# A change to a kernel

A Trainium2 kernel in raw Bass. Each change is traced through the code before it is run; then its result is given, and at the end why.

## The inputs

From the reference program:

~~~python
D_MODEL = 2048
BATCH = 1
SEQ = 256
DEPTH = 1
GRID_W = 64
CTX_LEN = 256
EPS = 1e-6
MLA_HEADS = 8
MLA_NOPE = 128
MLA_ROPE = 64
MLA_V = 128
MLA_Q_RANK = 512
MLA_KV_RANK = 512
MLA_SCALE = (MLA_NOPE + MLA_ROPE) ** -0.5
ROPE_BASE = 10000.0
NA_HEADS = 4
NA_HEAD_DIM = 128
NA_KH = 8
NA_KW = 16
NA_SCALE = NA_HEAD_DIM ** -0.5
FN_GROUPS = 4
FN_CH = 128
MLA_WIDTH = MLA_HEADS * MLA_V
NA_WIDTH = NA_HEADS * NA_HEAD_DIM
FN_WIDTH = FN_GROUPS * FN_CH
MIX_WIDTH = MLA_WIDTH + NA_WIDTH + FN_WIDTH
IN_SPLITS = (MLA_Q_RANK, MLA_KV_RANK, MLA_ROPE, NA_WIDTH, NA_WIDTH, NA_WIDTH, FN_WIDTH)
IN_COLS = sum(IN_SPLITS)
D_FF = 5632
CONV_W = 3
Q_BLOCK = 128
HEAD_DIM = 64
A_Q_HEADS = 16
A_KV_HEADS = 4
A_GROUP = A_Q_HEADS // A_KV_HEADS
WINDOW = 128
B_HEADS = 16
BLOCK = 128
D_FF_2 = ((8 * D_MODEL // 3 + 255) // 256) * 256
A_Q_W = A_Q_HEADS * HEAD_DIM
A_KV_W = A_KV_HEADS * HEAD_DIM
B_W = B_HEADS * HEAD_DIM
IN_WIDTH = sum(IN_SPLITS_2)
_drawn_inputs = setup_inputs
def setup_inputs(seed=0):
    out = dict(first_inputs(seed))
    for name, value in second_inputs(seed + 1).items():
        if name != "x":
            out[name + "_2"] = value
    return out
def setup_inputs(seed=0):
    import zlib
    import numpy as np
    out = dict(_drawn_inputs(seed))
    spreads = {}
    factors = {'g_attn': 7.577,
     'g_ffn': 3.292,
     'g_q': 8.0,
     'g_kv': 8.0,
     'na_rpb': 8.0,
     'conv_b': 4.058,
     'norm_mix_g_2': 5.144,
     'sink_logits_2': 17.777,
     'norm_ffn_g_2': 4.065,
     'norm_final_g_2': 7.653}
    for name, (base, spread) in spreads.items():
        noise = np.random.default_rng([zlib.crc32(name.encode()), seed]).standard_normal(out[name].shape)
        drawn = base * np.exp(spread * noise) if base else spread * noise
        out[name] = __import__('jax').numpy.asarray(drawn.astype(out[name].dtype))
    for name, factor in factors.items():
        out[name] = (out[name] * factor).astype(out[name].dtype)
    return out
~~~

## The kernel

This version passes the check below. Parts that the changes do not touch are left out, as marked.

~~~python
from contextlib import ExitStack
import numpy as np
import concourse.bass as bass
from concourse import mybir
F32 = mybir.dt.float32
F32R = mybir.dt.float32r
ALU = mybir.AluOpType
ACT = mybir.ActivationFunctionType
AX_X = mybir.AxisListType.X
P = 128
D = 2048
T = 256
KT = D // P
FF = 5632
FT = FF // P
R = 4
LEAD = R
CH = 1024
GW = 512
CPG = KT // 2
EPS = 1e-6
BIG = 1e30
MLA_H, NOPE, ROPE, VD, RANK = 8, 128, 64, 128, 512
RT = RANK // P
MLA_SCALE = (NOPE + ROPE) ** -0.5
NA_H, NA_ROWS, GRID_W, NA_KH, NA_KW = 4, 4, 64, 8, 16
NA_SCALE = 128 ** -0.5
FN_G = 4
HEADS = MLA_H + NA_H
# ... lines 30 to 32 left out
VEC = {}
def _vec(name, n):
    VEC[name] = (VEC["_n"] if "_n" in VEC else 0, n)
    VEC["_n"] = VEC[name][0] + n
for _name, _n in (("c", KT), ("c_ctx", KT), ("b_mod", 6 * KT), ("g_attn", KT), ("g_ffn", KT),
                  ("g_q", RT), ("g_kv", RT), ("conv_w", 3 * 2 * FT), ("conv_b", 2 * FT),
                  ("g_final", KT), ("g_mix2", KT), ("g_ffn2", KT), ("g_final2", KT),
# ... lines 40 to 46 stand in the diff
          ("bra", 4, 4), ("brb", 4, 4), ("out2", 4, CPG), ("up2", 22, CPG), ("down2", 4, FT // 2)]
BASE = {}
N_CHUNKS = 0
# ... lines 50 to 58 stand in the diff
               ("out", 16), ("up", 88), ("down", 16), ("qa", 8), ("kva", 2), ("qkb", 16),
               ("gates", 32), ("bra", 16), ("brb", 16), ("out2", 16), ("up2", 88), ("down2", 16)):
# ... lines 61 to 64 left out
for _s, _n in (("vn", 4), ("f", 2), ("ukv", 16), ("kva", 2), ("vb", 4)):
# ... lines 66 to 69 left out
for _i, (_s, _n) in enumerate((("x", KT), ("ctx", KT), ("cq", RT), ("ckv", RT), ("ckvc", RT),
                               ("ffn", KT), ("fin", KT), ("mix2", KT), ("ffn2", KT), ("fin2", KT))):
    NORM[_s] = (_t, _t // 2, _i, _n)
    _t += _n
def plus(base, it, per):
    return base if it is None else it * per + base
def host_tables():
# ... lines 77 to 88 left out
    rope = np.zeros((P, 2 * T + P), f)
    for s in range(2):
# ... lines 91 to 97 stand in the diff
    c = np.arange(P)
    angc = 2 * np.pi * ((c[:, None] * c[None, :]) % P) / P
# ... lines 100 to 103 left out
    col = np.arange(GRID_W)[None, :]
# ... lines 105 to 113 left out
def two_blocks(nc, xT, ctxT, vecs_d, w_mod, w_in, w_uq, w_ukv, rpb, w_fnet, w_out, w_up, w_down,
               w_in2, w_bra, w_brb, w_out2, w_up2, w_down2,
               base_tab, rope_tab, dft_tab, na_mask, stick_tab, dist_tab, outT):
    ctx = ExitStack()
    with ctx:
        def sem(name):
            return ctx.enter_context(nc.semaphore(name))
        top = [-(-nc.sbuf_base // 32) * 32]
        def place(name, shape, dt=F32, at=None):
            size = 4 * int(np.prod(shape[1:]))
            if at is None:
                at = top[0]
                top[0] += -(-size // 32) * 32
            assert at + size <= nc.sbuf_usable_end, (name, at + size - nc.sbuf_usable_end)
            return nc.alloc_sbuf_tensor_at(name, shape, dt, offset=at), at
        raw, _ = place("raw", [P, R, CH])
        hi, _ = place("hi", [P, R, CH], F32R)
        lo, _ = place("lo", [P, R, CH], F32R)
# ... lines 132 to 142 stand in the diff
        small, _ = place("small", [P, 8 * 24])
        rope, rope_at = place("rope", [P, 2 * T + P])
        cos, sin, rot = rope[:, 0:T], rope[:, T:2 * T], rope[:, 2 * T:2 * T + P]
        reg = top[0]
# ... lines 147 to 152 stand in the diff
        kre, _ = place("kre", [P, 2, T], at=reg + 68 * K1)
        kro, _ = place("kro", [P, 2, T], at=reg + 70 * K1)
        qn, _ = place("qn", [P, NA_H, T], at=reg + 72 * K1)
        kn, _ = place("kn", [P, NA_H, 2, T], at=reg + 76 * K1)
        vn, _ = place("vn", [P, 4, GW], at=reg + 84 * K1)
        f_sb, _ = place("f_sb", [P, 2, GW], at=reg + 92 * K1)
        ctx_x, _ = place("ctx_x", [P, KT, T], at=reg + 76 * K1)
        dft, _ = place("dft", [P, 4 * T + 2 * P], at=reg)
        wfn, _ = place("wfn", [P, FN_G, P], at=reg + 5 * K1)
        uv, _ = place("uv", [P, FN_G, 2 * T], at=reg + 7 * K1)
        spec, _ = place("spec", [P, FN_G, T], at=reg + 15 * K1)
        knope, _ = place("knope", [P, MLA_H, 2, T], at=reg)
        v_sb, _ = place("v_sb", [P, 4, MLA_H * VD], at=reg + 16 * K1)
        qnope, _ = place("qnope", [P, MLA_H, T], at=reg + 32 * K1)
        qrope, _ = place("qrope", [P, MLA_H // 2, T], at=reg + 40 * K1)
# ... lines 168 to 173 stand in the diff
        qa, _ = place("qa", [P, PAIRS, T], at=reg)
        ka, _ = place("ka", [P, 2, T], at=reg + 8 * K1)
        va, _ = place("va", [P, 2, A_KV * HD], at=reg + 10 * K1)
        qkb, _ = place("qkb", [P, 2 * PAIRS, T], at=reg + 12 * K1)
        vb, _ = place("vb", [P, 2, B_H * HD], at=reg + 28 * K1)
        gates, _ = place("gates", [P, 2 * KT, T], at=reg + 36 * K1)
        W3 = 3 * P
        sa, _ = place("sa", [P, 2, 2, W3], at=reg + 68 * K1)
        saT, _ = place("saT", [P, 2, 2, W3], at=reg + 74 * K1)
        sp_, _ = place("sp_", [P, 2, 2, W3], at=reg + 80 * K1)
        zb, _ = place("zb", [P, 3, 2, W3], at=reg + 86 * K1)
        lnb, _ = place("lnb", [P, 2, W3], at=tmp_at)
        dist, _ = place("dist", [P, 2 * P], at=tmp_at + 3 * K1)
        stick, _ = place("stick", [P, 4 * P], at=rope_at)
        pair2, _ = place("pair2", [P, KT, 2, T], F32R, reg)
        ps = ctx.enter_context(nc.psum_tensor("ps", [P, 8, 512], F32))
        def vec(name, i=0, n=1, it=None, per=0):
            o = VEC[name][0] + i
            if it is None:
                return vecs[:, o:o + n]
            return vecs[:, bass.ds(it * per + o, n)]
# ... lines 195 to 202 stand in the diff
        zeroed = sem("zeroed")
        turned, rope_mul, roped = sem("turned"), sem("rope_mul"), sem("roped")
        uv_done, uv_copied, spec_done, spec_copied, fn_done = (sem("uv_done"), sem("uv_copied"), sem("spec_done"),
                                                              sem("spec_copied"), sem("fn_done"))
        o_hi, o_lo = sem("o_hi"), sem("o_lo")
        scores, biased, maxed, negmax = sem("scores"), sem("biased"), sem("maxed"), sem("negmax")
        exps, recips, probs = sem("exps"), sem("recips"), sem("probs")
        flipped, flips_copied, mixed = sem("flipped"), sem("flips_copied"), sem("mixed")
        bias_masked = sem("bias_masked")
        resid = sem("resid")
        centre, sides, silu_done, prod = sem("centre"), sem("sides"), sem("silu_done"), sem("prod")
        hid_hi, hid_lo = sem("hid_hi"), sem("hid_lo")
        tmp_read, qb_scaled, gated, merged = (sem("tmp_read"), sem("qb_scaled"),
                                                         sem("gated"), sem("merged"))
        m_hi, m_lo = sem("m_hi"), sem("m_lo")
        sw_scores, sw_biased, sw_max, sw_neg = sem("sw_scores"), sem("sw_biased"), sem("sw_max"), sem("sw_neg")
        sw_exps, sw_sum, sw_probs, sw_flip, sw_flipc = (sem("sw_exps"), sem("sw_sum"), sem("sw_probs"),
                                                       sem("sw_flip"), sem("sw_flipc"))
        sb_z, sb_zb, sb_ln, sb_sp, sb_suffix, sb_d, sb_a = (sem("sb_z"), sem("sb_zb"), sem("sb_ln"), sem("sb_sp"),
                                                           sem("sb_suffix"), sem("sb_d"), sem("sb_a"))
        sb_step = sem("sb_step")
# ... lines 224 to 242 stand in the diff
                ds = [d.rearrange("p (k j n) -> p k j n", j=2, n=ROPE) for d in ds]
                return [[d[:, :, j] for d in ds] + [src] for j in range(2)]
            if BASE["uq"] <= c < BASE["ukv"]:
                n = 2 * 2 * (NOPE + ROPE)
                src = r[:, 0:n].rearrange("p (k m n) -> p k m n", k=2, m=2)
                ds = [d[:, 0:n].rearrange("p (k n) -> p k n", k=2) for d in ds]
# ... lines 249 to 251 left out
            if BASE["qa"] <= c < BASE["kva"]:
                return [[d[:, k * GW:(k + 1) * GW].rearrange("p (i a d) -> p i a d", i=4, a=2) for d in ds]
                        + [r[:, k * GW:(k + 1) * GW].rearrange("p (a i d) -> p i a d", i=4, a=2)] for k in range(2)]
# ... lines 255 to 261 stand in the diff
                    m = e.activation(h, r, ACT.Copy)
                m.then_inc(hi_ready, 1)
        def split_lo(e, a, b, it=None, per=0):
            for c in range(a, min(b, N_CHUNKS)):
                e.wait_ge(hi_ready, plus(c + 1, it, per))
# ... lines 267 to 272 stand in the diff
                e.wait_ge(lo_ready, plus(c + 1, it, per))
                for k in range(kpc):
                    kt = ch * kpc + k
                    if need is not None:
                        need(kt)
                    last = jobs(kt, split_view(hi, c, kpc, w)[:, k], split_view(lo, c, kpc, w)[:, k],
                                kt == 0, kt == n_chunks * kpc - 1)
                last.then_inc(weights_used, 1)
# ... lines 281 to 288 left out
        def tokens(e, out, whi, wlo, act, tt, first, last):
# ... lines 290 to 292 left out
            return e.matmul(out, ahi, whi, start=False, stop=last)
        @block.sync
# ... lines 295 to 317 stand in the diff
                    stream(w_in, stage, col, kts=8, n=ROPE, chunks=2)
                else:
# ... lines 320 to 359 left out
        def _(e):
            e.dma_start(base[:], base_tab).then_inc(s_tabs, 16)
# ... lines 362 to 364 left out
            e.wait_ge(weights_used, BASE["f"])
            e.dma_start(dft[:], dft_tab).then_inc(s_dft, 16)
            e.dma_start(wfn[:], w_fnet.rearrange("g c d -> c g d")).then_inc(s_dft, 16)
            e.wait_ge(weights_used, BASE["out"])
            e.dma_start(tmp[:, 3, 0:GRID_W], na_mask).then_inc(s_dft, 16)
            for r in range(NA_ROWS):
# ... lines 371 to 376 stand in the diff
            t0, s0, idx, n = NORM[name]
            if name not in ("x", "ctx"):
                e.wait_ge(norm_lo, sum(NORM[q][3] for q in PAIRED if NORM[q][2] < idx))
            for s in range(n // 2):
                if s0 + s >= 2:
                    e.wait_ge(sq_used, s0 + s - 1)
                e.activation(tmp[:, 2 * ((s0 + s) % 2):2 * ((s0 + s) % 2) + 2, :], src(2 * s), ACT.Square)\
                    .then_inc(sq_ready, 1)
            e.wait_ge(sq_used, s0 + n // 2)
            if idx >= 1:
                e.wait_ge(rinv_ready, idx)
            e.activation(std[:], ps[:, STAT[name], 0:T], ACT.Sqrt, bias=vec("eps"), scale=1.0 / (n * P))\
                .then_inc(std_ready, 1)
        STAT = {"x": 2, "ctx": 3, "cq": 0, "ckv": 5, "ckvc": 6, "ffn": 0, "fin": 0, "mix2": 1, "ffn2": 0, "fin2": 0}
        def stats(e, name):
            t0, s0, idx, n = NORM[name]
            for s in range(n // 2):
                e.wait_ge(sq_ready, s0 + s + 1)
                for k in range(2):
                    last = e.matmul(ps[:, STAT[name], 0:T], ones, tmp[:, 2 * ((s0 + s) % 2) + k, :],
                                    start=(s == 0 and k == 0), stop=(s == n // 2 - 1 and k == 1))
                last.then_inc(sq_used, 1)
        def inv_rms(e, name, slot=0):
            idx = NORM[name][2]
            e.wait_ge(std_ready, idx + 1)
            e.reciprocal(rinv[:, slot, :], std[:]).then_inc(rinv_ready, 1)
            e.wait_ge(rinv_ready, idx + 1)
        def norm_scale(e, name, t, src, g, slot=0, out=None):
# ... lines 405 to 409 left out
        PAIRED = {}
        _n = 0
        for _s in ("x", "ctx", "cq", "ckv", "ckvc", "ffn", "mix2", "ffn2"):
            PAIRED[_s] = _n
            _n += NORM[_s][3]
        def norm_hi_part(e, name, dst, shift=None):
# ... lines 416 to 420 left out
        def norm_lo_part(e, name, t, dst, shift=None):
# ... lines 422 to 428 left out
        def norm_apply(e, name, src, g, dst, shift=None, slot=0, after=None):
# ... lines 430 to 439 left out
        SH1, SC1, GT1, SH2, SC2, GT2 = (KT * i for i in range(6))
        def modv(which, off, t, n=1):
# ... lines 442 to 453 left out
        def sq_src(v):
            return lambda t: v[:, t:t + 2, :]
        RES = {"out": 0, "down": 16, "out2": 32, "down2": 48}
        @block.scalar
        def _(e):
# ... lines 459 to 473 stand in the diff
                        .then_inc(norm_hi, 1)
            def upto(a, stage, n):
# ... lines 476 to 482 stand in the diff
            norm_hi_part(e, "cq", SRC["cq"][2])
            at = upto(at, "kr", 2)
            at = upto(at, "qn", CPG)
            e.wait_ge(sums_ready, SUMS["ckv"] + 8)
# ... lines 487 to 492 left out
            e.wait_ge(weights_used, BASE["vn"] + CPG)
            for tt in range(4):
                e.activation(vn[:, tt, :], ps[:, 4 + tt, :], ACT.Copy).then_inc(rows_copied, 1)
# ... lines 496 to 512 left out
            for i in range(HEADS + 2):
# ... lines 514 to 522 left out
                if i < HEADS:
                    for t in range(2):
# ... lines 525 to 528 left out
                        src = ps[:, 2 * (i % 2) + t, :] if i < MLA_H else prob[:, i % 2, t, :]
                        e.activation(prob[:, i % 2, t, :], src, ACT.Exp, bias=small[:, 24 + n:25 + n],
                                     scale=MLA_SCALE if i < MLA_H else 1.0,
                                     accum_out=small[:, 48 + n:49 + n]).then_inc(exps, 1)
                if i >= 2:
                    h = i - 2
                    e.wait_ge(mixed, h + 1)
                    e.activation(pair[:, h, 0, :], ps[:, 6 + h % 2, 0:T], ACT.Copy).then_inc(o_hi, 1)
# ... lines 537 to 542 stand in the diff
                b = BASE[s_up]
                with e.Fori(0, 11) as j:
                    def tile_acts(group, buf):
                        for m in range(4):
                            e.wait_ge(sums_ready, plus(SUMS[s_up] + 4 * group + m + 1, j, 8))
                            if conv:
                                e.activation(buf[:, m, :], tmp[:, m, :], ACT.Identity,
                                             bias=vec("conv_b", FT * group + m, 1, j, 4),
                                             scale=vec("conv_w", 2 * FT + FT * group + m, 1, j, 4)).then_inc(centre, 1)
# ... lines 552 to 643 left out
            for g in range(4):
                b = BASE["brb"] + g * 4 + LEAD
                split_hi(e, b, b + 4)
                for m in range(4):
                    t = 4 * g + m
                    e.wait_ge(merged, t + 1)
                    e.activation(pair2[:, t, 0, :], gates[:, t, :], ACT.Copy).then_inc(m_hi, 1)
# ... lines 651 to 657 left out
            e.wait_ge(resid, RES["down2"] + 16)
            squares(e, "fin2", sq_src(x))
# ... lines 660 to 690 stand in the diff
            def upto(a, stage, n):
                b = BASE[stage] + n + LEAD
                split_lo(e, a, b)
                return b
# ... lines 695 to 701 stand in the diff
            at = upto(at, "ckv", CPG)
            e.wait_ge(weights_used, BASE["ckv"] + CPG)
# ... lines 704 to 709 left out
            e.wait_ge(weights_used, BASE["kr"] + 2)
# ... lines 711 to 732 left out
            e.wait_ge(weights_used, BASE["kn"] + CPG)
# ... lines 734 to 738 left out
            for g in range(4):
                at = upto(at, "uq", 2 * (g + 1))
                e.wait_ge(weights_used, BASE["uq"] + 2 * (g + 1))
                b = 4 * (g % 2)
# ... lines 743 to 748 stand in the diff
                    e.wait_ge(roped, 4 + 2 * (g - 1))
                e.tensor_tensor(tmp[:, g % 2, :], ps[:, g, 0:T], sin, ALU.mult).then_inc(rope_mul, 1)
                e.tensor_tensor(qrope[:, g, :], qrope[:, g, :], cos, ALU.mult).then_inc(roped, 1)
                e.wait_ge(rope_mul, 3 + g)
                e.wait_ge(roped, 5 + 2 * g)
                e.tensor_tensor(qrope[:, g, :], qrope[:, g, :], tmp[:, g % 2, :], ALU.add).then_inc(roped, 1)
# ... lines 755 to 757 left out
            for g in range(FN_G):
                e.wait_ge(o_hi, g + 1)
                e.tensor_tensor(pair[:, HEADS + g, 1, :], ps[:, 4 + g, 0:T], pair[:, HEADS + g, 0, :].bitcast(F32),
                                ALU.subtract).then_inc(o_lo, 1)
# ... lines 762 to 767 left out
            for i in range(HEADS + 2):
# ... lines 769 to 775 left out
                if i < HEADS:
                    for t in range(2):
# ... lines 778 to 794 left out
                        e.tensor_scalar(small[:, 24 + n:25 + n], small[:, n:n + 1],
                                        -(MLA_SCALE if i < MLA_H else 1.0), None, ALU.mult).then_inc(negmax, 1)
                if i >= 2:
                    h = i - 2
                    e.wait_ge(o_hi, FN_G + h + 1)
                    e.tensor_tensor(pair[:, h, 1, :], ps[:, 6 + h % 2, 0:T], pair[:, h, 0, :].bitcast(F32),
                                    ALU.subtract).then_inc(o_lo, 1)
                if i < HEADS:
                    for t in range(2):
                        n = 2 * i + t
                        e.wait_ge(exps, n + 1)
                        e.reciprocal(small[:, 72 + n:73 + n], small[:, 48 + n:49 + n]).then_inc(recips, 1)
# ... lines 807 to 812 stand in the diff
                    if it is None:
                        xt = x[:, t, :]
# ... lines 815 to 818 left out
                    e.wait_ge(sums_ready, plus(SUMS[stage] + t + 1, it, per_t))
                    e.scalar_tensor_tensor(out=xt, in0=tmp[:, m, :], scalar=1.0 if gv is None else gv, in1=xt,
                                           op0=ALU.mult, op1=ALU.add).then_inc(resid, 1)
            for g in range(4):
                at = upto(at, "out", (g + 1) * CPG)
# ... lines 824 to 830 stand in the diff
            def ffn(s_up, s_down, n_ffn, conv, gt):
                b, u = BASE[s_up], SUMS[s_up]
                with e.Fori(0, 11) as j:
                    def taps(group, buf, first):
                        for m in range(4):
                            e.wait_ge(centre, plus(4 * group + m + 1, j, 8))
                            e.scalar_tensor_tensor(out=buf[:, m, 1:T], in0=tmp[:, m, 0:T - 1],
                                                   scalar=vec("conv_w", FT * group + m, 1, j, 4),
                                                   in1=buf[:, m, 1:T], op0=ALU.mult, op1=ALU.add).then_inc(sides, 1)
                            e.wait_ge(sides, plus(first + 2 * m + 1, j, 16))
# ... lines 841 to 1001 left out
            with e.Fori(0, 2) as j:
                for g in range(2):
                    split_lo(e, b + LEAD + g * CPG, b + LEAD + (g + 1) * CPG, j, 2 * CPG)
                    e.wait_ge(weights_used, plus(b + (g + 1) * CPG, j, 2 * CPG))
# ... lines 1006 to 1014 left out
            for t in range(KT):
                norm_scale(e, "fin2", t, x[:, t, :], vec("g_final2", t), out=x[:, t, :])
# ... lines 1017 to 1039 stand in the diff
                        for bk, act in zip(banks, acts):
                            r = features(e, bk + m, whi[:, m * P:(m + 1) * P], wlo[:, m * P:(m + 1) * P], act(kt),
                                         first, last)
# ... lines 1043 to 1046 left out
            def pc(kt):
                return ctxpair[:, kt]
# ... lines 1049 to 1055 stand in the diff
            e.wait_ge(sums_ready, SUMS["ckv"] + 8)
            stats(e, "cq")
# ... lines 1058 to 1064 left out
            e.wait_ge(sums_ready, SUMS["kr"] + 2)
# ... lines 1066 to 1082 left out
            e.wait_ge(norm_lo, PAIRED["cq"] + RT)
            e.wait_ge(rows_copied, ROWS["f"] + 2)
            for g in range(4):
                if g >= 2:
                    e.wait_ge(sums_ready, SUMS["uq"] + 3 * (g - 1))
                def uq_jobs(kt, whi, wlo, first, last, b=4 * (g % 2)):
                    for m in range(2):
                        s = slice(m * NOPE, (m + 1) * NOPE)
                        features(e, b + m, whi[:, s], wlo[:, s], cqn[:, kt], first, last)
# ... lines 1092 to 1098 stand in the diff
            for g in range(FN_G):
                for tt in range(2):
# ... lines 1101 to 1115 left out
            for g in range(4):
                if g:
                    e.wait_ge(sums_ready, SUMS["ukv"] + 4 * g)
                    e.wait_ge(rows_copied, ROWS["ukv"] + 4 * g)
                def ukv_jobs(kt, whi, wlo, first, last):
# ... lines 1121 to 1124 left out
                    wv = [w.rearrange("p (m n) -> p m n", m=2)[:, :, NOPE:] for w in (whi, wlo)]
# ... lines 1126 to 1128 left out
                    return r
                group(e, BASE["ukv"] + 2 * g, 2, 2, GW, ukv_jobs)
# ... lines 1131 to 1136 stand in the diff
                    for t in range(2):
                        q, out = slice(t * P, (t + 1) * P), ps[:, 2 * (i % 2) + t, :]
                        if i < MLA_H:
                            e.matmul(out, qnope[:, i, q], knope[:, i].rearrange("p s t -> p (s t)"), start=True,
                                     stop=False)
                            kr = kro if i % 2 else kre
# ... lines 1143 to 1159 left out
                if i >= 2:
# ... lines 1161 to 1164 left out
                    for k in range(4):
                        v = v_sb[:, k, h * VD:(h + 1) * VD] if h < MLA_H else vn[:, k, (h - MLA_H) * P:(h - MLA_H + 1) * P]
# ... lines 1167 to 1178 stand in the diff
                with e.Fori(0, 11) as j:
                    for g in range(2):
                        e.wait_ge(sums_ready, plus(SUMS[s_up] - 4 + 4 * g, j, 8))
                        group(e, BASE[s_up] + g * CPG, CPG, 2, GW, wide([4 * g], [px]), j, 2 * CPG)
                e.wait_ge(hid_lo, 44 * (n_ffn + 1))
                with e.Fori(0, 2) as j:
                    for g in range(2):
                        e.wait_ge(sums_ready, plus(SUMS[s_down] - 4 + 4 * g, j, 8))
# ... lines 1187 to 1315 left out
def lay_out(inputs):
    g = {k: np.asarray(v) for k, v in inputs.items()}
    def cols(v):
        return np.ascontiguousarray(v.reshape(-1, P).T)
    vecs = np.zeros((P, NV), np.float32)
# ... lines 1321 to 1338 left out
    out = dict(
        xT=np.ascontiguousarray(g["x"][0].T), ctxT=np.ascontiguousarray(g["ctx"][0].T), vecs=vecs,
# ... lines 1341 to 1346 left out
def kernel(**inputs):
# ... lines 1348 to 1352 left out
    for name in _ORDER:
        a = np.ascontiguousarray(arrays[name])
        maps[f"in_{name}"] = a
        args.append(nc.dram_tensor(f"in_{name}", a.shape, mybir.dt.from_np(a.dtype), kind="ExternalInput").ap())
    args.append(nc.dram_tensor("outT", (D, T), F32, kind="ExternalOutput").ap())
# ... lines 1358 to 1360 left out
~~~

## The check

Each version is built for the chip and then run in the instruction-level simulator with its race detector on. The run must end, and the outputs must be finite and agree with the reference within bounds. A version can fail by a data race, a semaphore race, a deadlock, NaN or inf, wrong values, a read of memory that it has not written, or a refusal by the build. The simulator fills memory that was never written with NaN and refuses most reads of bytes that still belong to an earlier tile.

## Change 1, to the kernel above

~~~diff
--- before.py
+++ after.py
@@ -40,7 +40,7 @@
                   ("sink", 2 * A_H), ("eps", 1)):
     _vec(_name, _n)
 NV = VEC["_n"]
-STAGES = [("cq", 1, CPG), ("ckv", 1, CPG), ("kr", 1, 2), ("qn", 1, CPG), ("kn", 1, CPG),
+STAGES = [("mod1", 8, CPG), ("cq", 1, CPG), ("ckv", 1, CPG), ("kr", 1, 2), ("qn", 1, CPG), ("kn", 1, CPG),
           ("vn", 1, CPG), ("f", 1, CPG), ("uq", 4, 2), ("ukv", 4, 2), ("out", 4, CPG),
           ("up", 22, CPG), ("down", 4, FT // 2),
           ("qa", 2, CPG), ("kva", 1, CPG), ("qkb", 4, CPG), ("vb", 2, CPG), ("gates", 8, CPG),
@@ -50,9 +50,23 @@
 for _s, _g, _n in STAGES:
     BASE[_s] = N_CHUNKS
     N_CHUNKS += _g * _n
-MOD_G = 6 * D // GW
-MOD_CHUNKS = MOD_G * CPG
-assert MOD_CHUNKS % R == 0
+N_EXTRA = 4 * D // GW * CPG
+EXTRA = {}
+for _s, _k in (("ckv", 2), ("qn", 1), ("kn", 2), ("vn", 2), ("f", 1), ("ukv", 2)):
+    for _i in range(CPG):
+        EXTRA[BASE[_s] + _i] = _k
+ATT_EXTRA = 16
+for _i in range(R, 28):
+    EXTRA[BASE["out"] + _i] = 2 if _i % 3 == 0 else 1
+SEQ = []
+for _c in range(BASE["up"]):
+    SEQ.append(("weights", _c))
+    for _ in range(EXTRA.get(_c, 0) + (ATT_EXTRA if _c == BASE["out"] + R - 1 else 0)):
+        SEQ.append(("extra", sum(q[0] == "extra" for q in SEQ)))
+assert SEQ[-1][0] == "weights" and len(SEQ) == BASE["up"] + N_EXTRA and N_EXTRA % R == 0
+POS = {q: i for i, q in enumerate(SEQ)}
+def position(c):
+    return POS[("weights", c)] if c < BASE["up"] else c + N_EXTRA
 SUMS = {}
 N_SUMS = 0
 for _s, _n in (("cq", 4), ("ckv", 8), ("kr", 2), ("qn", 4), ("kn", 8), ("uq", 12), ("ukv", 16),
@@ -91,7 +105,9 @@
         rope[s * ROPE:(s + 1) * ROPE, 0:T] = np.cos(ang)
         rope[s * ROPE:(s + 1) * ROPE, T:2 * T] = np.sin(ang)
         rope[s * ROPE:(s + 1) * ROPE, 2 * T + s * ROPE:2 * T + (s + 1) * ROPE] = rot
-    base = np.concatenate([np.eye(P, dtype=f), np.ones((P, P), f)], axis=1)
+    pick = np.zeros((P, 2), f)
+    pick[0:4] = np.tile(np.eye(2, dtype=f), (2, 1))
+    base = np.concatenate([np.eye(P, dtype=f), np.ones((P, P), f), pick], axis=1)
     l = np.arange(T)
     angl = 2 * np.pi * ((l[:, None] * l[None, :]) % T) / T
     cl = np.concatenate([np.cos(angl), np.sin(angl)], axis=1)
@@ -132,11 +148,12 @@
         x, _ = place("x", [P, KT, T])
         pair, _ = place("pair", [P, KT, 2, T], F32R)
         tmp, tmp_at = place("tmp", [P, 4, T])
-        base, _ = place("base", [P, 2 * P])
-        ident, ones = base[:, 0:P], base[:, P:2 * P]
+        base, _ = place("base", [P, 2 * P + 2])
+        ident, ones, pick = base[:, 0:P], base[:, P:2 * P], base[0:4, 2 * P:2 * P + 2]
         vecs, _ = place("vecs", [P, NV])
         mod, _ = place("mod", [P, 2, 6 * KT])
         csil, _ = place("csil", [P, KT, 2])
+        csplit, _ = place("csplit", [P, KT, 4], F32R)
         gain, _ = place("gain", [P, 3, KT])
         std, _ = place("std", [P, T])
         rinv, _ = place("rinv", [P, 2, T])
@@ -147,6 +164,7 @@
         K1 = 1024
         ctxpair, _ = place("ctxpair", [P, KT, 2, T], F32R, reg)
         cq, _ = place("cq", [P, RT, T], at=reg + 32 * K1)
+        mrows, _ = place("mrows", [P, 2, GW], at=reg + 32 * K1)
         ckv, _ = place("ckv", [P, RT, 2, T], at=reg + 36 * K1)
         cqn, _ = place("cqn", [P, RT, 2, T], F32R, reg + 44 * K1)
         ckvn, _ = place("ckvn", [P, 2, RT, 2, T], F32R, reg + 52 * K1)
@@ -168,6 +186,7 @@
         prob, _ = place("prob", [P, 2, 2, 2 * T], at=reg + 44 * K1)
         probT, _ = place("probT", [P, 2, 4, T], at=reg + 52 * K1)
         bias, _ = place("bias", [P, NA_H, 2, T], at=reg + 60 * K1)
+        late, _ = place("late", [P, 4, GW], at=reg + 80 * K1)
         hid, _ = place("hid", [P, FT, 2, T], F32R, reg)
         gate, _ = place("gate", [P, 4, T], at=reg + 88 * K1)
         val, _ = place("val", [P, 4, T], at=reg + 92 * K1)
@@ -195,8 +214,10 @@
         landed = [sem(f"landed{i}") for i in range(R)]
         s_x, s_ctx, s_vecs, s_tabs = sem("x_landed"), sem("ctx_landed"), sem("vecs_landed"), sem("tabs_landed")
         s_dft, s_bias, s_stick, s_dist = sem("dft_landed"), sem("bias_landed"), sem("stick_landed"), sem("dist_landed")
-        mod_used, hi_ready, lo_ready, weights_used = sem("mod_used"), sem("hi_ready"), sem("lo_ready"), sem("weights_used")
+        mod_rows, mod_turned, hi_ready, lo_ready, weights_used = sem("mod_rows"), sem("mod_turned"), sem("hi_ready"), sem("lo_ready"), sem("weights_used")
         sums_ready, rows_copied = sem("sums_ready"), sem("rows_copied")
+        csplit_hi, csplit_lo = sem("csplit_hi"), sem("csplit_lo")
+        extra_used, mod_sum, late_mod, x_again = sem("extra_used"), sem("mod_sum"), sem("late_mod"), sem("x_again")
         silu_c, mod_ready, gain_ready = sem("silu_c"), sem("mod_ready"), sem("gain_ready")
         sq_ready, sq_used, std_ready, rinv_ready = sem("sq_ready"), sem("sq_used"), sem("std_ready"), sem("rinv_ready")
         scaled, norm_hi, norm_lo = sem("scaled"), sem("norm_hi"), sem("norm_lo")
@@ -224,19 +245,25 @@
         mixed2, o2_hi, o2_lo = sem("mixed2"), sem("o2_hi"), sem("o2_lo")
         stored = sem("stored")
         block = ctx.enter_context(nc.Block())
-        def load(e, c, dst, src, it=None, per=0):
-            prev = c - R
-            if prev >= MOD_CHUNKS:
-                e.wait_ge(lo_ready, plus(prev - MOD_CHUNKS + 1, it, per))
+        def slot(c):
+            return position(c) % R
+        def load(e, p, dst, src, it=None, per=0):
+            prev = p - R
+            if prev >= len(SEQ):
+                e.wait_ge(lo_ready, plus(prev - N_EXTRA + 1, it, per))
             elif prev >= 0:
-                e.wait_ge(mod_used, plus(prev + 1, it, per))
-            e.dma_start(dst, src).then_inc(landed[c % R], 16)
-        def raw_view(c, k, n):
-            return raw[:, c % R, 0:k * n].rearrange("p (k n) -> p k n", k=k)
+                kind, i = SEQ[prev]
+                if kind == "weights":
+                    e.wait_ge(lo_ready, plus(i + 1, it, per))
+                else:
+                    e.wait_ge(extra_used, 2 * (i + 1))
+            e.dma_start(dst, src).then_inc(landed[p % R], 16)
+        def raw_view(p, k, n):
+            return raw[:, p % R, 0:k * n].rearrange("p (k n) -> p k n", k=k)
         def split_view(part, c, k, n):
             return part[:, c % R, 0:k * n].rearrange("p (k n) -> p k n", k=k)
         def pieces(c, *parts):
-            r = raw[:, c % R, :]
+            r = raw[:, slot(c), :]
             ds = [p[:, c % R, :] for p in parts]
             if BASE["kr"] <= c < BASE["kr"] + 2:
                 src = r[:, 0:CH // 2].rearrange("p (k n) -> p k n", n=ROPE)
@@ -255,7 +282,7 @@
             return [ds + [r]]
         def split_hi(e, a, b, it=None, per=0):
             for c in range(a, min(b, N_CHUNKS)):
-                e.wait_ge(landed[c % R], plus(16 * ((c + MOD_CHUNKS) // R + 1), it, 16 * per // R))
+                e.wait_ge(landed[slot(c)], plus(16 * (position(c) // R + 1), it, 16 * per // R))
                 if c >= R:
                     e.wait_ge(weights_used, plus(c - R + 1, it, per))
                 for h, r in pieces(c, hi):
@@ -267,6 +294,42 @@
                 for l, h, r in pieces(c, lo, hi):
                     m = e.tensor_tensor(l, r, h.bitcast(F32), ALU.subtract)
                 m.then_inc(lo_ready, 1)
+                if EXTRA.get(c, 0):
+                    i = SEQ[position(c) + 1][1]
+                    accumulate(e, i, i + EXTRA[c])
+        def late_acc(i):
+            if i < 12:
+                return x[:, 2 * (i % 8):2 * (i % 8) + 2, :].rearrange("p a t -> p (a t)")
+            return late[:, i - 12, :]
+        def accumulate(e, a, b):
+            for i in range(a, b):
+                p = POS[("extra", i)]
+                e.wait_ge(landed[p % R], 16 * (p // R + 1))
+                acc = late_acc(i // CPG)
+                for k in range(2):
+                    kt = 2 * (i % CPG) + k
+                    w, c = raw_view(p, 2, GW)[:, k, :], csil[:, kt, 0:1]
+                    if kt == 0:
+                        if 8 <= i // CPG < 12:
+                            e.wait_ge(mod_sum, 1)
+                        e.tensor_scalar(acc, w, c, None, ALU.mult).then_inc(extra_used, 1)
+                    else:
+                        e.wait_ge(extra_used, 2 * i + k)
+                        e.scalar_tensor_tensor(out=acc, in0=w, scalar=c, in1=acc, op0=ALU.mult, op1=ALU.add)\
+                            .then_inc(extra_used, 1)
+        def late_sums(e, a, b, bank):
+            e.wait_ge(extra_used, 2 * CPG * b)
+            for i in range(a, b):
+                for m in range(4):
+                    col = 4 * (i - a) + m
+                    r = e.matmul(ps[:, bank, col:col + 1], late_acc(i)[:, m * P:(m + 1) * P], ones[:, 0:1],
+                                 start=True, stop=True)
+            r.then_inc(mod_sum, 1)
+        def late_bias(e, n, a, b, bank):
+            e.wait_ge(mod_sum, n)
+            o = 2 * KT + 4 * a
+            k = 4 * (b - a)
+            e.tensor_tensor(mod[:, 0, o:o + k], ps[:, bank, 0:k], vec("b_mod", o, k), ALU.add).then_inc(late_mod, 1)
         def group(e, c0, n_chunks, kpc, w, jobs, it=None, per=0, need=None):
             for ch in range(n_chunks):
                 c = c0 + ch
@@ -295,23 +358,27 @@
         def _(e):
             e.dma_start(vecs[:], vecs_d).then_inc(s_vecs, 16)
             wm = w_mod.rearrange("(t p) n -> p t n", p=P)
-            for ch in range(CPG):
-                load(e, ch, raw_view(ch, 2, GW), wm[:, 2 * ch:2 * ch + 2, 0:GW])
-                if ch == 1:
+            def extras(p):
+                while p + 1 < len(SEQ) and SEQ[p + 1][0] == "extra":
+                    p += 1
+                    i = SEQ[p][1]
+                    ch, col = i % CPG, 2 * D + i // CPG * GW
+                    load(e, p, raw_view(p, 2, GW), wm[:, 2 * ch:2 * ch + 2, col:col + GW])
+            for c in range(8 * CPG):
+                g, ch = c // CPG, c % CPG
+                col = (D + g * GW) % (2 * D)
+                load(e, c, raw_view(c, 2, GW), wm[:, 2 * ch:2 * ch + 2, col:col + GW])
+                if c == 6:
                     e.dma_start(x[:], xT.rearrange("(t p) n -> p t n", p=P)).then_inc(s_x, 16)
-                if ch == 3:
+                if c == 22:
                     e.dma_start(ctx_x[:], ctxT.rearrange("(t p) n -> p t n", p=P)).then_inc(s_ctx, 16)
-            with e.Fori(1, MOD_G) as g:
-                for ch in range(CPG):
-                    e.wait_ge(mod_used, g * CPG + (ch - R + 1))
-                    e.dma_start(raw_view(ch, 2, GW), wm[:, 2 * ch:2 * ch + 2, bass.ds(g * GW, GW)])\
-                        .then_inc(landed[ch % R], 16)
             def stream(w, stage, col, g=0, it=None, per=0, col_per=0, kts=2, n=GW, chunks=CPG):
                 wv = w.rearrange("(t p) n -> p t n", p=P)
                 for ch in range(chunks):
-                    c = MOD_CHUNKS + BASE[stage] + g * chunks + ch
+                    p = position(BASE[stage] + g * chunks + ch)
                     cols = slice(col, col + n) if it is None else bass.ds(it * col_per + col, n)
-                    load(e, c, raw_view(c, kts, n), wv[:, kts * ch:kts * (ch + 1), cols], it, per)
+                    load(e, p, raw_view(p, kts, n), wv[:, kts * ch:kts * (ch + 1), cols], it, per)
+                    extras(p)
             for stage, col in (("cq", 0), ("ckv", 512), ("kr", 1024), ("qn", 1088), ("kn", 1600), ("vn", 2112),
                                ("f", 2624)):
                 if stage == "kr":
@@ -371,6 +438,8 @@
                 a0 = NA_KH - 1 - r
                 src = rpb[:, :, a0:a0 + NA_ROWS, :].rearrange("w h a c -> w h (a c)")
                 e.dma_start(bias[(r % 2) * GRID_W:(r % 2 + 1) * GRID_W, :, r // 2, :], src).then_inc(s_bias, 16)
+            e.wait_ge(mod_sum, 2)
+            e.dma_start(x[:], xT.rearrange("(t p) n -> p t n", p=P)).then_inc(x_again, 16)
             e.wait_ge(weights_used, BASE["gates"])
             e.dma_start(stick[:], stick_tab).then_inc(s_stick, 16)
         def squares(e, name, src, bank_free=None):
@@ -459,15 +528,25 @@
             e.wait_ge(s_vecs, 16)
             for v, name in enumerate(("c", "c_ctx")):
                 e.activation(csil[:, :, v], vec(name, 0, KT), ACT.Silu).then_inc(silu_c, 1)
-            e.wait_ge(s_x, 16)
-            squares(e, "x", sq_src(x))
-            e.wait_ge(s_ctx, 16)
-            squares(e, "ctx", sq_src(ctx_x))
+            e.wait_ge(silu_c, 2)
+            e.activation(csplit[:, :, 0:2], csil[:], ACT.Copy).then_inc(csplit_hi, 1)
+            split_hi(e, 0, LEAD)
+            for g in range(8):
+                split_hi(e, LEAD + g * CPG, LEAD + (g + 1) * CPG)
+                e.wait_ge(weights_used, (g + 1) * CPG)
+                if g >= 2:
+                    e.wait_ge(mod_turned, g - 1)
+                e.activation(mrows[0:4, g % 2, :], ps[0:4, g % 2, :], ACT.Copy).then_inc(mod_rows, 1)
+                if g == 0:
+                    e.wait_ge(s_x, 16)
+                    squares(e, "x", sq_src(x))
+                if g == 2:
+                    e.wait_ge(s_ctx, 16)
+                    squares(e, "ctx", sq_src(ctx_x))
             norm_hi_part(e, "x", SRC["x"][2], SRC["x"][3])
-            split_hi(e, 0, LEAD)
             e_ctx = NORM["ctx"][0]
             for i in range(CPG):
-                split_hi(e, LEAD + i, LEAD + i + 1)
+                split_hi(e, BASE["cq"] + LEAD + i, BASE["cq"] + LEAD + i + 1)
                 for t in (2 * i, 2 * i + 1):
                     e.wait_ge(scaled, e_ctx + t + 1)
                     e.activation(ctxpair[:, t, 0, :], tmp[:, t % 4, :], ACT.Identity, bias=modv(1, SH1, t))\
@@ -476,7 +555,7 @@
                 b = BASE[stage] + n + LEAD
                 split_hi(e, a, b)
                 return b
-            at = LEAD + CPG
+            at = BASE["cq"] + LEAD + CPG
             at = upto(at, "ckv", CPG)
             e.wait_ge(sums_ready, SUMS["cq"] + 4)
             squares(e, "cq", sq_src(cq))
@@ -537,6 +616,7 @@
             for g in range(4):
                 at = upto(at, "out", (g + 1) * CPG)
             e.wait_ge(resid, RES["out"] + 16)
+            e.wait_ge(mod_sum, 3)
             squares(e, "ffn", sq_src(x))
             norm_hi_part(e, "ffn", SRC["ffn"][2], SRC["ffn"][3])
             def ffn(s_up, s_down, n_ffn, conv):
@@ -660,31 +740,36 @@
         @block.vector
         def _(e):
             e.wait_ge(s_vecs, 16)
-            e.sem_inc(mod_ready, 1)
-            inv_rms(e, "x", 0)
-            inv_rms(e, "ctx", 1)
-            with e.Fori(0, MOD_G // 2) as g:
-                for s in range(2):
-                    e.wait_ge(mod_used, g * (2 * CPG) + (s + 1) * CPG)
-                    v = ps[:, s, 0:8].rearrange("p (m v) -> p v m", v=2)
+            e.wait_ge(csplit_hi, 1)
+            e.tensor_tensor(csplit[:, :, 2:4], csil[:], csplit[:, :, 0:2].bitcast(F32), ALU.subtract)\
+                .then_inc(csplit_lo, 1)
+            split_lo(e, 0, LEAD + 4)
+            for g in range(8):
+                split_lo(e, LEAD + 4 + g * CPG, min(LEAD + 4 + (g + 1) * CPG, BASE["cq"] + LEAD))
+                if g == 1:
+                    inv_rms(e, "x", 0)
+                if g == 3:
+                    inv_rms(e, "ctx", 1)
+                e.wait_ge(mod_turned, g + 1)
+                o = (KT + 4 * g) % (2 * KT)
+                e.tensor_tensor(mod[:, :, o:o + 4], ps[:, 4 + g % 2, 0:8].rearrange("p (m v) -> p v m", v=2),
+                                vec("b_mod", o, 4).unsqueeze(1).to_broadcast([P, 2, 4]), ALU.add)\
+                    .then_inc(mod_ready, 1)
+                if g == 3:
+                    e.wait_ge(mod_ready, 4)
                     for w in range(2):
-                        e.tensor_tensor(mod[:, w, bass.ds(g * 8 + 4 * s, 4)], v[:, w, :],
-                                        vecs[:, bass.ds(g * 8 + VEC["b_mod"][0] + 4 * s, 4)], ALU.add)\
-                            .then_inc(mod_ready, 1)
-            e.wait_ge(mod_ready, 2 * MOD_G + 1)
-            for i, (w, off, gname) in enumerate(((0, SC1, "g_attn"), (1, SC1, "g_attn"), (0, SC2, "g_ffn"))):
-                e.scalar_tensor_tensor(out=gain[:, i, :], in0=mod[:, w, off:off + KT], scalar=1.0,
-                                       in1=vec(gname, 0, KT), op0=ALU.add, op1=ALU.mult).then_inc(gain_ready, 1)
-            e.wait_ge(gain_ready, 3)
+                        e.scalar_tensor_tensor(out=gain[:, w, :], in0=mod[:, w, SC1:SC1 + KT], scalar=1.0,
+                                               in1=vec("g_attn", 0, KT), op0=ALU.add, op1=ALU.mult)\
+                            .then_inc(gain_ready, 1)
+            e.wait_ge(mod_ready, 8)
+            e.wait_ge(gain_ready, 2)
             src, g_, dst, shift = SRC["x"]
             norm_apply(e, "x", src, g_, dst, shift)
-            split_lo(e, 0, LEAD)
             src, g_, dst, shift = SRC["ctx"]
             for i in range(CPG):
-                split_lo(e, LEAD + i, LEAD + i + 1)
+                split_lo(e, BASE["cq"] + LEAD + i, BASE["cq"] + LEAD + i + 1)
                 for t in (2 * i, 2 * i + 1):
-                    if t >= 4:
-                        e.wait_ge(norm_lo, PAIRED["ctx"] + t - 3)
+                    e.wait_ge(norm_lo, PAIRED["ctx"] + t - 3)
                     norm_scale(e, "ctx", t, src(t), g_(t), 1)
                 for t in (2 * i, 2 * i + 1):
                     norm_lo_part(e, "ctx", t, dst, shift)
@@ -695,7 +780,7 @@
             def sum_out(bank, out):
                 e.tensor_reduce(out, ps[:, bank, :].rearrange("p (s t) -> p t s", s=2), AX_X, ALU.add)\
                     .then_inc(sums_ready, 1)
-            at = LEAD + CPG
+            at = BASE["cq"] + LEAD + CPG
             e.wait_ge(weights_used, BASE["cq"] + CPG)
             for m in range(4):
                 sum_out(m, cq[:, m, :])
@@ -743,6 +828,7 @@
                 sum_out(b, qnope[:, 2 * g, :])
                 sum_out(b + 1, qnope[:, 2 * g + 1, :])
                 sum_out(b + 2, qrope[:, g, :])
+            late_bias(e, 1, 0, 8, 3)
             for g in range(4):
                 e.wait_ge(turned, 2 + g)
                 if g >= 2:
@@ -807,6 +893,13 @@
                         e.wait_ge(recips, n + 1)
                         pb = prob[:, i % 2, t, :]
                         e.tensor_scalar(pb, pb, small[:, 72 + n:73 + n], None, ALU.mult).then_inc(probs, 1)
+                if i < 8:
+                    accumulate(e, 80 + 2 * i, 82 + 2 * i)
+            late_bias(e, 2, 8, 12, 2)
+            e.wait_ge(late_mod, 2)
+            e.scalar_tensor_tensor(out=gain[:, 2, :], in0=mod[:, 0, SC2:SC2 + KT], scalar=1.0,
+                                   in1=vec("g_ffn", 0, KT), op0=ALU.add, op1=ALU.mult).then_inc(gain_ready, 1)
+            e.wait_ge(gain_ready, 3)
             def residual(stage, g, gt, it=None, per_t=0, bank=None):
                 for m in range(4):
                     t = 4 * g + m
@@ -824,7 +917,11 @@
                 e.wait_ge(weights_used, BASE["out"] + (g + 1) * CPG)
                 for m in range(4):
                     sum_out(4 * (g % 2) + m, tmp[:, m, :])
+                if g == 0:
+                    e.wait_ge(x_again, 16)
                 residual("out", g, GT1)
+            late_bias(e, 3, 12, 16, 2)
+            e.wait_ge(late_mod, 3)
             e.wait_ge(resid, RES["out"] + 16)
             inv_rms(e, "ffn")
             norm_apply(e, "ffn", *SRC["ffn"])
@@ -1017,23 +1114,30 @@
         @block.tensor
         def _(e):
             e.wait_ge(s_tabs, 32)
-            stats(e, "x")
-            stats(e, "ctx")
-            e.wait_ge(silu_c, 2)
-            with e.Fori(0, MOD_G // 2) as g:
-                for s in range(2):
-                    for ch in range(CPG):
-                        c = s * CPG + ch
-                        e.wait_ge(landed[c % R], g * (16 * 2 * CPG // R) + 16 * (c // R + 1))
-                        if ch == 0:
-                            e.wait_ge(mod_ready, g * 4 + 1)
-                        for k in range(2):
-                            for m in range(4):
-                                last = e.matmul(ps[:, s, 2 * m:2 * m + 2],
-                                                raw_view(c, 2, GW)[:, k, m * P:(m + 1) * P], csil[:, 2 * ch + k, :],
-                                                start=(ch == 0 and k == 0 and m == 0),
-                                                stop=(ch == CPG - 1 and k == 1), skip_group_check=True)
-                        last.then_inc(mod_used, 1)
+            e.wait_ge(csplit_lo, 1)
+            def turn_mod(g):
+                e.wait_ge(mod_rows, g + 1)
+                if g >= 2:
+                    e.wait_ge(mod_ready, g - 1)
+                for m in range(4):
+                    r = e.matmul(ps[:, 4 + g % 2, 2 * m:2 * m + 2], mrows[0:4, g % 2, m * P:(m + 1) * P], pick,
+                                 start=True, stop=True)
+                r.then_inc(mod_turned, 1)
+            for g in range(8):
+                def mod_jobs(kt, whi, wlo, first, last):
+                    e.matmul(ps[0:4, g % 2, :], csplit[:, kt, :], whi, start=first, stop=False)
+                    return e.matmul(ps[0:4, g % 2, :], csplit[:, kt, :], wlo, start=False, stop=last)
+                def between(kt):
+                    if kt == 0 and g >= 2:
+                        e.wait_ge(mod_rows, g - 1)
+                    if kt == 8 and g >= 1:
+                        turn_mod(g - 1)
+                group(e, g * CPG, CPG, 2, GW, mod_jobs, need=between)
+                if g == 0:
+                    stats(e, "x")
+                if g == 2:
+                    stats(e, "ctx")
+            turn_mod(7)
             def wide(banks, acts, n=4):
                 def jobs(kt, whi, wlo, first, last):
                     for m in range(n):
@@ -1049,7 +1153,8 @@
             def normed(name):
                 return lambda kt: e.wait_ge(norm_lo, PAIRED[name] + kt + 1)
             e.wait_ge(std_ready, 2)
-            e.wait_ge(mod_ready, 2 * MOD_G + 1)
+            e.wait_ge(mod_rows, 8)
+            e.wait_ge(mod_ready, 8)
             group(e, BASE["cq"], CPG, 2, GW, wide([0], [px]), need=normed("x"))
             e.wait_ge(sums_ready, SUMS["cq"] + 4)
             group(e, BASE["ckv"], CPG, 2, GW, wide([4, 0], [px, pc]), need=normed("ctx"))
@@ -1092,7 +1197,9 @@
                     s = slice(2 * NOPE, 2 * (NOPE + ROPE))
                     return features(e, b + 2, whi[:, s], wlo[:, s], cqn[:, kt], first, last)
                 group(e, BASE["uq"] + 2 * g, 2, 2, 2 * (NOPE + ROPE), uq_jobs)
+            late_sums(e, 0, 8, 3)
             e.wait_ge(sums_ready, SUMS["uq"] + 12)
+            e.wait_ge(late_mod, 1)
             for g in range(4):
                 e.matmul(ps[:, g, 0:T], rot, qrope[:, g, :], start=True, stop=True).then_inc(turned, 1)
             e.wait_ge(s_dft, 32)
@@ -1131,6 +1238,9 @@
             e.wait_ge(sums_ready, SUMS["ukv"] + 16)
             e.wait_ge(rows_copied, ROWS["ukv"] + 16)
             for i in range(HEADS + 2):
+                if i == HEADS + 1:
+                    e.wait_ge(exps, 2 * HEADS)
+                    late_sums(e, 8, 12, 2)
                 if i < HEADS:
                     if i >= 2:
                         e.wait_ge(exps, 2 * (i - 1))
@@ -1167,12 +1277,15 @@
                         m = e.matmul(ps[:, 6 + h % 2, 0:T], v, probT[:, h % 2, k, :], start=(k == 0), stop=(k == 3))
                     m.then_inc(mixed, 1)
             e.wait_ge(o_lo, FN_G + HEADS)
+            e.wait_ge(late_mod, 2)
             for g in range(4):
                 if g >= 2:
                     e.wait_ge(sums_ready, SUMS["out"] + 4 * (g - 1))
                 group(e, BASE["out"] + g * CPG, CPG, 2, GW, wide([4 * (g % 2)], [px]))
+            late_sums(e, 12, 16, 2)
             e.wait_ge(sums_ready, SUMS["out"] + 16)
             stats(e, "ffn")
+            e.wait_ge(late_mod, 3)
             def ffn(s_up, s_down, n_ffn, name, stat_no):
                 e.wait_ge(std_ready, stat_no)
                 e.wait_ge(norm_lo, PAIRED[name] + KT)
~~~

### Trace

1. The diff in order.
 - STAGES gains `mod1` (8 groups of 8 chunks), so every BASE moves by 64.
 - `EXTRA`, `SEQ`, `POS` and `position` interleave 128 raw-only chunks.
 - `pick` widens `base` to 258 columns. `csplit`, `mrows` (reg+32K) and `late` (reg+80K) are new.
 - Semaphores `mod_rows, mod_turned, csplit_hi/lo, extra_used, mod_sum, late_mod, x_again` are added. `load`, `raw_view`, `pieces` and `split_hi` go by position.
 - `accumulate`, `late_sums` and `late_bias` are new. Sync loads follow SEQ; x is reloaded on `mod_sum` 2.
 - Scalar, vector and tensor get a new modulation prologue (banks 0, 1, 4, 5). Late sums use bank 3 and then bank 2 twice.

2. Counts. `N_EXTRA` = 16*8 = 128. EXTRA gives 16+8+16+16+8+16 = 80, and ATT adds 16. For `out`, i runs 4..27, with eight multiples of 3: 16+16 = 32. The total is 128. The last four entries are weights out+28..31. BASE: cq 64, ckv 72, out 130, up 162, so len(SEQ) is 290. For c = 162, prev = 286 is weights 158, wait 159+per*it; for c = 166, prev = 290 gives 163. The forms agree inside a Fori, and 128 % 4 = 0 keeps slots and landed counts aligned.

3. Raw slot reuse: can a load overwrite an unread extra? Its wait is `extra_used` 2*(i+1), and each extra increments twice. The vector engine handles weights c and then its extras, in SEQ order. Attention takes indices 80..95 and out+4 begins with 96. Closed.

4. Prologue matmul: `csplit[:, kt, :]` has columns hi c, hi ctx, lo c, lo ctx. Output `ps[0:4, g % 2, :]` is one full bank, streamed by hi and lo weights. `pick` adds rows 0+2 and 1+3. Vector column o = (16+4g)%32 matches column (D+512g)%2D: g=0 gives 16, g=4 gives 0, g=7 gives 12. `pick` comes with the base DMA, and the tensor waits `s_tabs` 32. In `turn_mod` each start=True clears the bank's bits, not its data, as the Trainium skill's PSUM page states; every column is one closed matmul, so nothing is lost.

5. Does the prologue deadlock? Scalar splits 0..3, then 4..11 on `weights_used` up to 8. Vector splits 0..7, then 8..15, whose hi comes from scalar trips 0 and 1. Group 0 finishes, scalar copies mod_rows 1, squares x run, stats x follow. Group 1 at kt 8 runs turn 0, and vector bias 0 follows. Middle, g=3: turn 2 waits mod_rows 3 and mod_ready 2 (bias 1), which needs turn 1 in group 2. The ctx std wants rinv_ready 1, given in vector trip 1 without further scalar work. Last: scalar reaches chunk 67 on weights_used 64, copies row 8, then turn 7 and bias 7. It drains.

6. Reuse there: bank g%2 waits mod_rows g-1, the copy of g-2. mrows waits mod_turned g-1, the turn of g-2. Bank 4+g%2 waits mod_ready g-1. The cq group waits mod_rows 8 and mod_ready 8. `cq` overlays mrows but is summed only after weights_used of cq, behind turn 7 on the tensor queue, where matmuls complete in order. Closed.

7. Vector blocks in the uq loop: at g=2, upto covers ukv+0, whose extra 64 (group 8) waits `mod_sum` 1. Can the tensor reach it? All uq chunks were split at g=1 (end uq+8). Tensor uq g=3 wants SUMS uq+6, the sums of vector g=0 and 1, issued before the block. `late_sums(0, 8, 3)` wants extra_used 128, the 64 extras through f. It proceeds. Bank 3 is outside 0-2 and 4-6, and the turn on bank 3 waits late_mod 1.

8. Could less raw lookahead starve scalar? At upto kr, qn+3 needs position-4 = qn+1, already split by vector's upto ckv. At ukv g=0, ukv+5 needs the extras of ukv+3, consumed in the uq loop. At ukv g=3, out+3 needs the extras of ukv+7, from vector g=1. Some vector and sync lines in the middle are left out; nothing printed closes a cycle.

9. x as scratch: groups 0..7 fill x, 8..11 overwrite x[:, 0:8]. The first write follows chunk 72's split in the ctx loop, after norm_apply of x; scalar's squares precede std_ready, which inv_rms waited on. Overwrites wait mod_sum 1, the tensor's read. Reload waits mod_sum 2, which waits extra_used 192, all twelve groups; residual g=0 waits x_again. Groups 12..15 go to `late`.

10. `late` covers reg+80..88K, over kn (76..84K) and vn (84..92K). Its first write is extra 96 at out+4, after vector has passed all `o_hi`, hence `mixed` 12 and every score. hid also covers 80..88K; the scalar's wait on mod_sum 3 and late_mod 3 precede the FFN.

11. Bank 2 at i = 13: `exps` 24 means the scores of i = 11 were read. The out group waits late_mod 2. Closed.

12. Bank 2 after `out`: out g=2 filled banks 0-3, but the tensor's last sums wait is +8, for g=0 and 1. extra_used 256 is met during vector's upto g=2 (through out+27), before the g=2 sums. Is that a race? Tensor g=3 needs lo_ready of out+28..31, split in vector's g=3 upto. Before that, residual g=2 waits `sums_ready` SUMS+t+1 for t = 8..11, so bank 2 was read. Ordered.

13. Late values: o = 32+4a matches column 2D+512*group. `acc` as stationary with a ones column sums over partitions. Each accumulate step with kt > 0 waits 2*i+k, exactly the prior count. GT1 and SC2 are read after late_mod 2, GT2 after late_mod 3; scalar reads SH2 behind resid. PSUM reaches vector with one PSUM input per instruction. New SBUF is 256+32 bytes outside overlays.

14. Weighing: no fault is found. The riskiest access is the last `late_sums` write of bank 2, closed by lo_ready of out+28 behind residual's sums_ready waits. What remains is left-out sync and vector lines, and the builder's view of a four-column F32R stationary operand. The forecast is a pass.

Verdict before the run: it passes the check (chance of passing: 77 in 100).

### Result

The version passed the check.

## Why change 1 passed

A near version failed with a data race:

~~~text
RaceCondition: Single-core race (core 0)
WRITE(tmp_54) without proper synchronization with prior op READ(tmp_54) which is DVE instruction #111, but this WRITE is only synchronized with DVE instructions through #110.
[cut]
~~~

From that version to this one:

~~~diff
--- before.py
+++ after.py
@@ -770,6 +770,5 @@
                 split_lo(e, BASE["cq"] + LEAD + i, BASE["cq"] + LEAD + i + 1)
                 for t in (2 * i, 2 * i + 1):
-                    if t >= 4:
-                        e.wait_ge(norm_lo, PAIRED["ctx"] + t - 3)
+                    e.wait_ge(norm_lo, PAIRED["ctx"] + t - 3)
                     norm_scale(e, "ctx", t, src(t), g_(t), 1)
                 for t in (2 * i, 2 * i + 1):
~~~

The weakest place is `tmp` between the two norms on the vector engine. `norm_apply(e, "x", ...)` now stands directly before the context loop. `e.wait_ge(norm_lo, PAIRED["ctx"] + t - 3)` runs for every t: with `PAIRED["ctx"]` = 16, t = 0..3 wait for 13..16, likely the last x tiles' lo parts that read the four `tmp` slots.

The near version kept `if t >= 4:`, so t = 0..3 had no such wait. Its message names a `tmp_54` write ordered only through DVE #110, while the read is #111. The exact pair is likely one of those first context writes against a late x read; `norm_lo_part` is left out.

In the kernel before the change the same `if` was safe. `split_lo(e, 0, LEAD)` followed the x norm. Then `split_lo(e, LEAD + i, ...)` waited `hi_ready` 5, whose scalar split waited `weights_used` 1, which needed `lo_ready` 1, raised after the x reads. Now cq's first four lo parts are split before the x norm. The same chain through `weights_used` `BASE["cq"]` + 1 reaches only the `norm_lo` increments of kt 0 and 1.

The deciding rule, read from the message, is that program order on one engine does not order this write after the read; a wait must cover it. Harm on a chip was not run.

The trace in hindsight. The forecast was right, but no step decided the real risk: step 1 omits the removed `if t >= 4:`, and no step tests `tmp` between the x and context norms.

Step 5 is false: "turn 2 waits mod_rows 3 and mod_ready 2 (bias 1)". `turn_mod(2)` waits `mod_ready` g-1 = 1, which is bias 0; step 6 has the right form. The drain conclusion survives.

Steps 7 and 8 rest partly on left-out vector and sync lines. The result settles, in the simulator, step 14's doubts about those lines and the four-column stationary operand. Step 12's bank 2 chain recounts correctly: residual g=2 covers t = 8..11 before out+28 is split.

To carry over. When a change moves work between two uses of a rotating buffer on one engine, recheck every wait skipped for the first trips: the removed work may have carried the only semaphore chain covering the earlier reads.
